# A change to a kernel

A Trainium2 kernel in raw Bass. Each change is traced through the code before it is run; then its result is given, and at the end why.

## The inputs

From the reference program:

~~~python
D_MODEL = 1024
BATCH = 1
SEQ = 1024
DEPTH = 2
N_A = max(1, DEPTH // 2)
N_B = DEPTH - N_A
D_CONV = D_MODEL
CONV_K = 3
N_HEADS = 16
HEAD_DIM = D_MODEL // N_HEADS
D_ATTN = N_HEADS * HEAD_DIM
Q_BLOCK = 128
EPS = 1e-6
DEPTH_2 = 1
CHUNK = 64
POOL_WINDOWS = (2, 4, 8, 16)
N_POOL_GROUPS = len(POOL_WINDOWS)
POOL_GROUP_DIM = D_MODEL // 8
POOL_DIM = N_POOL_GROUPS * POOL_GROUP_DIM
N_HEADS_2 = 8
HEAD_DIM_2 = D_MODEL // 16
V_HEAD_DIM = 2 * HEAD_DIM_2
QK_DIM = N_HEADS_2 * 2 * HEAD_DIM_2
V_DIM = N_HEADS_2 * V_HEAD_DIM
IN_DIM = POOL_DIM + 2 * QK_DIM + V_DIM
D_FF = 4 * D_MODEL
N_BRANCHES = 2
_drawn_inputs = setup_inputs
def setup_inputs(seed=0):
    out = dict(first_inputs(seed))
    for name, value in second_inputs(seed + 1).items():
        if name != "x":
            out[name + "_2"] = value
    return out
def setup_inputs(seed=0):
    import zlib
    import numpy as np
    out = dict(_drawn_inputs(seed))
    spreads = {}
    factors = {'a_mod_b': 3.24,
     'a_norm_g': 3.092,
     'kv_mod_b': 8.0,
     'kv_norm_g': 8.0,
     'b_mod_b': 7.354,
     'b_norm_g': 8.0,
     'g_k_2': 3.519,
     'g_sub_2': 2.973,
     'b_gate_2': 8.0,
     'pool_scale_2': 3.918}
    for name, (base, spread) in spreads.items():
        noise = np.random.default_rng([zlib.crc32(name.encode()), seed]).standard_normal(out[name].shape)
        drawn = base * np.exp(spread * noise) if base else spread * noise
        out[name] = __import__('jax').numpy.asarray(drawn.astype(out[name].dtype))
    for name, factor in factors.items():
        out[name] = (out[name] * factor).astype(out[name].dtype)
    return out
~~~

## The kernel

This version passes the check below. Parts that the changes do not touch are left out, as marked.

~~~python
from contextlib import ExitStack
import numpy as np
import concourse.bass as bass
from concourse import mybir
F32 = mybir.dt.float32
F32R = mybir.dt.float32r
ALU = mybir.AluOpType
ACT = mybir.ActivationFunctionType
AX_X = mybir.AxisListType.X
ds = bass.ds
P = 128
D = 1024
S = 1024
KT = D // P
ST = S // P
HALF = 512
# ... lines 17 to 23 left out
C_KV = C_AOUT + KT
C_QZ = C_KV + 2 * KT
# ... lines 26 to 35 stand in the diff
N_MODS_A = 2 * KT
N_MODS = 8 * KT
# ... lines 38 to 47 left out
NC_ = K_LAM + 4 * HD
POOL_W = (2, 4, 8, 16)
# ... lines 50 to 57 stand in the diff
    USED[_name] = _at
    _at = tuple(x + y for x, y in zip(_at, _k))
_q = USED["qz"]
USED["qz"] = (_q[0] - 1, _q[1] + 1, _q[2])
FILL = {name: KT * n for n, name in enumerate(("a", "kv", "qz", "y", "mix", "ab", "ffn"))}
SCALED = {name: KT * n for n, name in enumerate(("a", "kv", "qz", "mix", "ffn"))}
class Links:
    def __init__(self, eng, sem):
        self.eng, self.sem, self.n = eng, sem, 0
# ... lines 67 to 80 left out
            self.eng.wait_ge(self.sem, self.i * self.per + (self.n + self.k))
def blocks_of(t, g):
# ... lines 83 to 88 stand in the diff
          (7, 5, 0, 0), (9, 3, 0, 0), (10, 2, 0, 4), (18, 2, 0, 0))
B_HALF = {2: 0, 4: 1, 6: 2, 7: 3}
# ... lines 91 to 96 left out
def block_kernel(nc, xt, cb, vecs, consts, mods, wst, out):
    with ExitStack() as ctx:
        def sem(name):
            return ctx.enter_context(nc.semaphore(name))
        at = [nc.sbuf_base]
# ... lines 102 to 109 left out
        HH = place("HH", KT * S, F32R)
        HL = place("HL", KT * S, F32R)
        WR0 = place("WR0", D)
# ... lines 113 to 115 left out
        at[0] = (at[0] + 127) // 128 * 128
# ... lines 117 to 132 left out
        T = [t[:, 0:S] for t in TMP]
# ... lines 134 to 159 left out
        ATL = [nc.alloc_sbuf_tensor_at(f"ATL{i}", [P, 2 * S], F32R, offset=XAT + 8 * S * (2 + i)) for i in range(2)]
        r = [ATT0]
        slots = (ATT0 + 127) // 128 * 128
        STG = {name: [nc.alloc_sbuf_tensor_at(f"STG{name}{i}", [P, S], F32, offset=slots + 4 * S * n)
                      for i, n in enumerate(places)] for name, places in (("y", (6, 8, 10, 11)), ("ab", (0, 2, 4, 6)))}
        r = [ATT0]
# ... lines 166 to 171 stand in the diff
        dSQ, dRS, dP1 = (place("d" + n, S, F32, r) for n in ("SQ", "RS", "P1"))
        dOT = [place(f"dOT{i}", S, F32, r) for i in range(2)]
        dP0 = [place(f"dP0{i}", S, F32, r) for i in range(2)]
        dBIAS = [place(f"dBIAS{i}", S, F32, r) for i in range(2)]
        r = [MOD_AT]
        dBD = place("dBD", P, F32, r)
# ... lines 178 to 183 stand in the diff
            return nc.dram_tensor(name, [KT, P, S], F32, kind="Internal").ap()
        k_hi, k_lo = (scratch(n) for n in ("k_hi", "k_lo"))
        v_hl = nc.dram_tensor("v_hl", [KT, P, 2 * S], F32, kind="Internal").ap()
        y_b, m_p, g_a, y_d, x_b, x_d = (scratch(n) for n in ("y_b", "m_p", "g_a", "y_d", "x_b", "x_d"))
# ... lines 188 to 197 left out
        def row(t, i):
            return t[i] if isinstance(i, int) else t[ds(i, 1)].rearrange("a p c -> (a p) c")
# ... lines 200 to 203 left out
        def vec(name, i=0):
            return col(VEC, i + _V[name])
# ... lines 206 to 211 left out
        ld_w = sem("ld_w")
        w_hi = sem("w_hi")
        w_lo = sem("w_lo")
        chunk_done = sem("chunk_done")
        free = [sem(f"free{p}") for p in range(3)]
# ... lines 217 to 229 left out
        f_lo = sem("f_lo")
# ... lines 231 to 265 left out
        ga_st = sem("ga_st")
# ... lines 267 to 270 left out
        d_lo = sem("d_lo")
# ... lines 272 to 286 left out
        d_av = sem("d_av")
        d_o = sem("d_o")
# ... lines 289 to 294 stand in the diff
        ld_xr = sem("ld_xr")
        x_new = sem("x_new")
# ... lines 297 to 305 stand in the diff
                sp.dma_start(X[:, 2 * g * S:2 * (g + 1) * S], xt[:, 2 * g * S:2 * (g + 1) * S]).then_inc(ld_x[g], 16)
                if g == 0:
                    sp.dma_start(IDF[:, :], consts[:, K_ID:K_ID + P]).then_inc(ld_c, 16)
                    sp.dma_start(T[0][:, 0:P], consts[:, K_TRI:K_TRI + P]).then_inc(ld_c, 16)
            sp.dma_start(WR0[:, :], wst[0]).then_inc(ld_w, 16)
# ... lines 311 to 316 left out
            sp.wait_ge(f_lo, FILL["a"] + KT)
            def load_mod(m):
                sp.wait_ge(mod_done, m)
                sp.dma_start(MR, row(mods, m)).then_inc(ld_mod, 16)
# ... lines 321 to 330 left out
            with sp.Fori(0, KT) as i:
                load_w(2 * i + (C_KV + 3))
                sp.dma_start(row(x_b, i), kt(X, i)).then_inc(st_x, 16)
                sp.wait_ge(free[2], i + (USED["kv"][2] + 1))
                sp.dma_start(row(v_hl, i), VS[:, :].bitcast(F32)).then_inc(st_v, 16)
                load_w(2 * i + (C_KV + 4))
                sp.wait_ge(free[1], i + (USED["kv"][1] + 1))
                sp.dma_start(row(k_hi, i), KSH[:, :].bitcast(F32)).then_inc(st_k, 16)
                sp.dma_start(row(k_lo, i), KSL[:, :].bitcast(F32)).then_inc(st_k, 16)
# ... lines 340 to 347 stand in the diff
            def load_kv(j, par):
                for src, dst in ((k_hi, bKH), (k_lo, bKL), (v_hl, bV)):
                    sp.dma_start(dst[par][:, :].bitcast(F32), row(src, j)).then_inc(b_ld, 16)
            sp.wait_ge(f_lo, FILL["qz"] + KT)
            load_kv(0, 0)
            load_w(C_QZ + 3)
            def attention_b(j, par, first=False):
                load_w(2 * j + (C_QZ + 4))
                if not first:
                    sp.wait_ge(b_o, ST // 2 * j)
                    sp.dma_start(row(y_b, j - 1), bZS[1 - par][:, :]).then_inc(b_st, 16)
# ... lines 359 to 366 left out
            operand_back(y_b, "y")
            sp.wait_ge(b_o, ST // 2 * KT)
            for k in range(KT):
                sp.dma_start(kt(X, k), x_b[k]).then_inc(ld_xr, 16)
            with sp.Fori(0, KT) as c:
# ... lines 372 to 420 stand in the diff
                sp.dma_start(T[n % 2], g_a[n]).then_inc(ab_ld[n % 2], 16)
                sp.dma_start(T[2 + n % 2], m_p[n]).then_inc(ab_ld[n % 2], 16)
                if n < KT - 1:
                    load_w(C_AB + 3 + n)
            with sp.Fori(0, KT) as n:
                load_w(n + (C_WO + 2))
            with sp.Fori(0, FFQ * 2 * KT) as n:
                load_w(n + (C_FF + 2))
            with sp.Fori(0, KT // 2) as i:
                for m in range(2):
                    s = (C_FF + m) % 2
                    sp.wait_ge(free[s], i + (USED["ff"][s] + (2 * FFQ - 1) * KT // 2 + 1))
                    sp.dma_start(row(out, 2 * i + m), kt(X, 2 * i + m)).then_inc(st_out, 16)
            sp.wait_ge(st_out, 16 * KT)
        @block.tensor
        def _(pe):
# ... lines 437 to 442 left out
            def step(c, slot, pair, RH, RL, k, nk=KT, read=None):
                if k == 0:
                    pe.wait_ge(w_hi, c + 1)
                    pe.wait_ge(w_lo, c + 1)
                b = slice(k * P, (k + 1) * P)
                last = mm3(pair * S, WH[slot][:, b], WL[slot][:, b], RH, RL, k, k == 0, k == nk - 1)
                if k == nk - 1:
                    last.then_inc(chunk_done, 1)
                elif read is not None:
                    last.then_inc(read, 1)
            def chunk(c, slot, pair, used, RH=HH, RL=HL, nk=KT, operand=None):
                pe.wait_ge(free[pair], used)
                for k in range(nk):
                    if operand:
                        pe.wait_ge(operand[0], operand[1] + (k + 1))
                    step(c, slot, pair, RH, RL, k, nk)
# ... lines 459 to 471 left out
            def chunks(name, base, n, RH, RL, operand=None, first=0):
                u = USED[name]
                with pe.Fori(first, n // 2) as i:
                    for m in range(2):
                        s = (base + m) % 2
                        chunk(2 * i + (base + m), s, s, i + u[s], RH, RL, operand=operand if m == 0 else None)
# ... lines 478 to 535 left out
            def next_chunk(c, slot, name, k):
                if k == 0:
                    pe.wait_ge(free[0], USED["bout" if name == "y" else name][0])
                pe.wait_ge(f_lo, FILL[name] + k + 1)
                step(c, slot, 0, HH, HL, k)
            u = USED["qz"]
            two_chunks(C_QZ, (0, 1), (0, 1), (u[0] + 1, u[1] - 1), (f_lo, FILL["qz"]))
            def attention_b(j, par, fill=True, first=False):
# ... lines 544 to 597 left out
                def steps(n):
                    nonlocal k
                    for _ in range(n if fill else 0):
                        half, i = k // (3 * KT), k % (3 * KT)
                        ci, c0, kb = half // 2, half % 2 * HALF, i // 3
                        c = 2 * j + (C_QZ + 2 + ci)
                        if i == 0:
                            if not (first and half == 0):
                                pe.wait_ge(b_df, 4 * j + half)
                            if c0 == 0:
                                pe.wait_ge(w_hi, c + 1)
                                pe.wait_ge(w_lo, c + 1)
                        l, rr = ((WH, HH), (WH, HL), (WL, HH))[i % 3]
                        last = pe.matmul(PS[:, 0:HALF], l[ci][:, kb * P:(kb + 1) * P],
                                         rr[:, kb * S + c0:kb * S + c0 + HALF], start=i == 0, stop=i == 3 * KT - 1)
                        if i == 3 * KT - 1:
                            last.then_inc(chunk_done if c0 else b_dn, 1)
                        k += 1
# ... lines 616 to 649 left out
            uu = USED["pool"]
            s0, s1 = C_POOL % 2, (C_POOL + 1) % 2
            two_chunks(C_POOL, (s0, s1), (s0, s1), (uu[s0], uu[s1]), (f_lo, FILL["mix"]))
# ... lines 653 to 659 stand in the diff
            for g in range(4):
# ... lines 661 to 667 left out
                last.then_inc(p_g if g < 3 else chunk_done, 1)
# ... lines 669 to 674 left out
            def group_sums(n):
                pe.wait_ge(d_sq, n)
                for h in (0, HALF):
                    last = pe.matmul(PS[:, h:h + HALF], dBD[:, :], dSQ[:, h:h + HALF], start=True, stop=True)
                last.then_inc(d_ss, 1)
            def turn_values(j, par):
                pe.wait_ge(d_v, j + 1)
                for t in range(ST):
# ... lines 683 to 691 stand in the diff
                chunk(C_QKV2 + n, (C_QKV2 + n) % 2, 0, ud[0] + n)
# ... lines 693 to 696 left out
            def attention_d(j, par, fill=True, first=False):
# ... lines 698 to 707 left out
                def scores(s):
                    n = (s + 1) * P
                    q = slice(s * P, (s + 1) * P)
                    if s == 4 and not first:
                        pe.wait_ge(d_lo, j)
# ... lines 713 to 736 left out
                    value_sum(s % ST, s // 2 % 2, dVH[v], dVL[v]).then_inc(d_av, 1)
# ... lines 738 to 744 stand in the diff
                        step(3 * j + (C_QKV2 + 3 + c), (C_QKV2 + 3 * par + 3 + c) % 2, 0, HH, HL, k % KT)
                        k += 1
                pe.wait_ge(d_split, j + 1)
                for s in range(ST):
# ... lines 749 to 752 left out
                    if s == 2 and not first:
                        output_sums(3 * j + 2)
# ... lines 755 to 784 stand in the diff
            chunks("wo", C_WO, KT, GH, GL, operand=(g_lo, KT))
            sum_squares(5 * KT, T[1])
            u = USED["ff"]
# ... lines 788 to 801 left out
        def _(act):
            links = Links(act, act_link)
            def split_w(c, slot):
                act.wait_ge(ld_w, 16 * c + 16)
                if not (isinstance(c, int) and c == 0):
                    act.wait_ge(chunk_done, c)
                act.activation(WH[slot][:, :], WR0[:, :], ACT.Identity).then_inc(w_hi, 1)
# ... lines 809 to 811 left out
            def fill_hi(name, shift=None, before=None):
                for k in range(KT):
# ... lines 814 to 817 left out
                    act.activation(kt(HH, k), T[2 + k % 2], ACT.Identity, **kw).then_inc(f_hi, 1)
                    if name == "a" and k == 0:
                        split_w1()
            def operand_hi(name, k, own):
                if k < KT - 2:
                    times = (1 + (k % 4 < 2)) * (name == "ab") + k // 4 + 1
                    act.wait_ge(back[k % 4], 16 * times)
                src = STG[name][k % 4] if k < KT - 2 else own[k % 2]
                act.activation(kt(HH, k), src[:, :], ACT.Identity).then_inc(f_hi, 1)
            def split_w1():
                act.wait_ge(ld_w, 32)
                act.activation(WH[1][:, :], WR0[:, :], ACT.Identity).then_inc(w_hi, 1)
            act.wait_ge(ld_cb, 16)
            act.activation(TP, CB, ACT.Sigmoid).then_inc(s_sig, 1)
# ... lines 832 to 848 left out
            with act.Fori(0, KT) as j:
                act.wait_ge(chunk_done, 4 * j + 2)
                act.activation(T[2], PAIR[0], ACT.Identity).then_inc(free[0], 1)
# ... lines 852 to 854 left out
                act.wait_ge(chunk_done, 4 * j + 5)
                act.wait_ge(free[1], 2 * j + 2)
                act.activation(T[2], PAIR[1], ACT.Sigmoid).then_inc(ain_sg, 1)
                split_w(4 * j + 5, 1)
                act.wait_ge(ain_y, j + 1)
                act.activation(kt(GH, j), T[3], ACT.Identity).then_inc(g_hi, 1)
            def squares_of_new(name, base, added, ahead):
                with act.Fori(0, KT // 2) as i:
                    for m in range(2):
# ... lines 864 to 866 left out
                        act.wait_ge(free[s], i + (USED[name][s] + 1))
# ... lines 868 to 876 left out
            def values_hi(i):
                act.wait_ge(chunk_done, 2 * i + (C_KV + 2))
                act.activation(VST[:, :], PAIR[0], ACT.Identity).then_inc(free[0], 1)
# ... lines 880 to 899 left out
            act.wait_ge(chunk_done, C_QZ + 2)
            act.activation(bQH[0][:, :], PAIR[0], ACT.Identity).then_inc(b_qh, 1)
            split_w(C_QZ + 2, 0)
            act.wait_ge(chunk_done, C_QZ + 3)
            act.activation(bZS[0][:, :], PAIR[1], ACT.Sigmoid).then_inc(b_sg, 1)
            def attention_b(j, par, fill=True, first=False):
                def turned(t, h):
# ... lines 907 to 910 left out
                    for g in range(len(GROUP_BLOCKS[t % ST])):
                        bl = blocks_of(t % ST, g)
                        act.wait_ge(b_t, NB * j + (pair_group(t, h, g) + 1))
                        act.activation(at_blocks(ATH[h], t % 2, bl[0], bl[-1] + 1),
                                       turned_blocks(len(bl), turn_bank(t, h, g, not fill)), ACT.Identity).then_inc(b_ath, 1)
                def weigh(t, h):
                    n = (t + 1) * P
                    src = PS[:, (1 + h) * S:(1 + h) * S + n]
                    act.wait_ge(b_s, 2 * ST * j + (2 * t + h + 1))
                    act.activation(bB[t % 2][h][:, 0:n], src, ACT.Sigmoid, scale=HD ** -0.5)
                    act.activation(src, src, ACT.Sigmoid, scale=-HD ** -0.5).then_inc(b_c, 1)
                def lower(t, h):
# ... lines 923 to 928 left out
                    act.activation(bOT[rows, :], PS[other, OB + 2 * h * P:OB + 2 * (h + 1) * P], ACT.Identity).then_inc(b_oc, 1)
                def evict(i):
# ... lines 931 to 933 left out
                    else:
                        act.wait_ge(chunk_done, 2 * j + (C_QZ + 4 + i // 2))
                    if i < 2:
                        act.activation(bQH[1 - par][:, cols], PS[:, 0:HALF], ACT.Identity).then_inc(b_dh, 1)
                    else:
                        if i == 2 and not first:
                            act.wait_ge(b_st, 16 * j)
                        act.activation(bZS[1 - par][:, cols], PS[:, 0:HALF], ACT.Sigmoid).then_inc(b_dh, 1)
# ... lines 942 to 970 left out
            act.wait_ge(f_lo, FILL["y"] + KT)
            with act.Fori(0, KT // 2) as i:
                for m in range(2):
                    s = (C_BOUT + m) % 2
                    split_w(2 * i + (C_BOUT + m + 1), 1 - s)
                    act.wait_ge(free[s], i + (USED["bout"][s] + 1))
                    act.wait_ge(sq_added, 4 * i + (2 * KT + 2 * m))
                    act.activation(T[2], kt(X, 2 * i + m), ACT.Square).then_inc(sq, 1)
                    act.activation(T[3], kt(X, 2 * i + m), ACT.Square, scale=vec("final_g", 2 * i + m)).then_inc(sq, 1)
# ... lines 980 to 989 left out
            for g in range(4):
                c = C_POOL + g
                act.wait_ge(chunk_done, c + 2)
                split_w(c + 2, c % 2)
# ... lines 994 to 1006 stand in the diff
                else:
                    act.wait_ge(chunk_done, C_GRP + 2)
                act.activation(kt(YPH, g), PAIR[g % 2], ACT.Identity, scale=vec("pool_scale", g)).then_inc(p_yh, 1)
            s0, s1 = C_GP % 2, (C_GP + 1) % 2
            with act.Fori(0, KT) as n:
                split_w(2 * n + (C_GP + 1), s1)
                act.wait_ge(chunk_done, 2 * n + (C_GP + 2))
                act.activation(T[1], PAIR[s0], ACT.Sigmoid, bias=vec("b_gate", n)).then_inc(free[s0], 1)
                split_w(2 * n + (C_GP + 2), s0)
                act.wait_ge(free[s1], n + (USED["gp"][s1] + 1))
# ... lines 1017 to 1019 left out
            def squares_d(c, raw, n):
                act.wait_ge(chunk_done, c + 2)
                act.activation(raw[:, :], PAIR[0], ACT.Identity)
                if not (isinstance(n, int) and n == 1):
                    act.wait_ge(d_rs, n - 1)
                act.activation(dSQ[:, :], PAIR[0], ACT.Square).then_inc(d_sq, 1)
# ... lines 1026 to 1034 stand in the diff
            def exp_d(n, sem, count):
                act.wait_ge(sem, count)
                if not (isinstance(n, int) and n == 1):
                    act.wait_ge(d_n, n - 1)
                act.activation(dRS[:, :], dSQ[:, :], ACT.Exp, scale=-0.5).then_inc(d_rs, 1)
            def hi_d(dst, src, n):
                act.wait_ge(d_n, n)
                act.activation(dst[:, :], src[:, :], ACT.Identity).then_inc(d_hi, 1)
            def stage_values(c, par):
                act.wait_ge(chunk_done, c + 2)
                act.activation(dVR[par][:, :], PAIR[0], ACT.Identity).then_inc(d_v, 1)
            act.wait_ge(d_lam, 3)
            for n, (hi, raw) in enumerate(((dQH[0], dQR[0]), (dKH[0], dKR[0]))):
                split_w(C_QKV2 + n + 1, (C_QKV2 + n + 1) % 2)
                squares_d(C_QKV2 + n, raw, n + 1)
                ln_d(n + 1)
                exp_d(n + 1, free[0], ud[0] + n + 1)
# ... lines 1052 to 1057 stand in the diff
                def turned(s, g):
                    if s < 0 and first or g >= len(GROUP_BLOCKS[s % ST]):
# ... lines 1060 to 1064 left out
                    act.activation(at_blocks(ATH[s // 2 % 2], s % 2, bl[0], bl[-1] + 1), turned_blocks(len(bl)),
                                   ACT.Identity).then_inc(d_ath, 1)
                for s in range(ST):
# ... lines 1068 to 1070 left out
                        hi_d(dKH[nxt], dKR[nxt], 3 * j + 4)
                    turned(s - 1, 0)
# ... lines 1073 to 1078 stand in the diff
                        ln_d(3 * j + (3 if s == 4 else 4))
                    w = (s + 1) * P
                    act.wait_ge(d_max, 2 * ST * j + (2 * s + 1))
                    act.activation(dP1[:, 0:w], dP1[:, 0:w], ACT.Exp, bias=SM[:, 3:4], scale=-1.0,
                                   accum_out=SM[:, 5:6]).then_inc(d_exp, 1)
                    act.wait_ge(d_max, 2 * ST * j + (2 * s + 2))
                    act.activation(dP0[s % 2][:, 0:w], dP0[s % 2][:, 0:w], ACT.Exp, bias=SM[:, 2:3], scale=-1.0,
                                   accum_out=SM[:, 4:5]).then_inc(d_exp, 1)
                    if late:
                        turned(s - 1, 1)
# ... lines 1089 to 1096 stand in the diff
                            act.activation(dSQ[:, :], dOT[nxt][:, :], ACT.Square).then_inc(d_sq, 1)
# ... lines 1098 to 1107 stand in the diff
                        split_w(3 * j + (C_QKV2 + 5), (C_QKV2 + 3 * par + 5) % 2)
                    if s == 4:
                        exp_d(3 * j + 3, free[0], used + 2)
                    if s == 5:
                        squares_d(3 * j + (C_QKV2 + 4), dKR[nxt], 3 * j + 4)
                        split_w(3 * j + (C_QKV2 + 6), (C_QKV2 + 3 * par + 6) % 2)
                    if s == 6:
                        exp_d(3 * j + 4, free[0], used + 3)
# ... lines 1116 to 1128 stand in the diff
            with act.Fori(0, (KT - 2) // 2) as i:
# ... lines 1130 to 1141 stand in the diff
            split_w(C_FF + 1, (C_FF + 1) % 2)
            act.wait_ge(ss, 5)
            root(T[0], PAIR[2], TP)
            fill_hi("ffn")
            u = USED["ff"]
            with act.Fori(0, FFQ) as q:
                with act.Fori(0, KT // 2) as i:
                    for m in range(2):
                        s = (C_FF + m) % 2
                        act.wait_ge(chunk_done, 2 * i + 2 * KT * q + (C_FF + m + 2))
                        act.activation(T[m], PAIR[s], ACT.Relu).then_inc(ff_r, 1)
                        split_w(2 * i + 2 * KT * q + (C_FF + m + 2), s)
                        act.wait_ge(free[s], i + KT * q + (u[s] + 1))
                        act.activation(kt(GH, 2 * i + m), T[2 + m], ACT.Identity).then_inc(g_hi, 1)
# ... lines 1156 to 1159 left out
        def _(dve):
# ... lines 1161 to 1167 left out
            def add_square(n, acc, src):
# ... lines 1169 to 1171 left out
                dve.tensor_tensor(acc, acc, src, ALU.add).then_inc(sq_added, 1)
            def fill_lo(name, n_rs, scale, shift=None, before=None):
                for k in range(KT + 1):
                    if k < KT:
# ... lines 1176 to 1179 left out
                        if k >= 2:
                            dve.wait_ge(f_lo, FILL[name] + k - 1)
                        mul_mul(T[2 + k % 2], kt(X, k), scale(k), T[0]).then_inc(ftmp, 1)
                    if k:
                        dve.wait_ge(f_hi, FILL[name] + k)
# ... lines 1185 to 1191 left out
                        lo.then_inc(f_lo, 1)
            def operand_lo(name, k, own):
                dve.wait_ge(f_hi, FILL[name] + k + 1)
                src = STG[name][k % 4] if k < KT - 2 else own[k % 2]
                low(kt(HL, k), src[:, :], kt(HH, k)).then_inc(f_lo, 1)
# ... lines 1197 to 1201 left out
            dve.memset(ONES[:, :], 1.0).then_inc(chunk_done, 1)
# ... lines 1203 to 1382 left out
            for g, w in enumerate(POOL_W):
                c = C_POOL + g
                dve.wait_ge(free[c % 2], USED["pool"][c % 2] + g // 2 + 1)
# ... lines 1386 to 1401 left out
            with dve.Fori(0, KT) as n:
                dve.wait_ge(free[s0], n + (USED["gp"][s0] + 1))
                dve.wait_ge(chunk_done, 2 * n + (C_GP + 3))
                dve.tensor_tensor(T[2], PAIR[s1], T[1], ALU.mult).then_inc(free[s1], 1)
# ... lines 1406 to 1428 left out
            def attention_d(j, par, fill=True, first=False):
# ... lines 1430 to 1437 left out
                def outputs(s):
# ... lines 1439 to 1445 left out
                    dve.tensor_copy(dOT[par if s >= 0 else nxt][:, (t - 1) * P:(t + 1) * P], PS[:, o:o + 2 * P]).then_inc(d_o, 1)
                for s in range(ST):
# ... lines 1448 to 1454 left out
                    bias = dBIAS[par][:, S - n:S]
                    negated(dP1[:, 0:n], PS[:, 2 * S:2 * S + n], bias, SM[:, 3:4]).then_inc(d_max, 1)
                    negated(dP0[s % 2][:, 0:n], PS[:, S:S + n], bias, SM[:, 2:3]).then_inc(d_max, 1)
# ... lines 1458 to 1462 left out
                    late = s in (5, 7)
# ... lines 1464 to 1475 left out
                    if s == 0:
                        dve.wait_ge(d_hi, 3 * j + 3)
                        low(dVL[par][:, :], PAIR[0], dVH[par][:, :]).then_inc(free[0], 1)
# ... lines 1479 to 1497 stand in the diff
            with dve.Fori(0, (KT - 2) // 2) as i:
                links.round(i, 2 * 4 * ST)
                for m in range(2):
                    attention_d(2 * i + (1 + m), 1 - m)
            links.end((KT - 2) // 2)
            attention_d(KT - 1, 1, fill=False)
            for n in range(KT):
                s = n % 2
# ... lines 1506 to 1511 stand in the diff
                dve.wait_ge(g_hi, KT + n + 1)
                low(kt(GL, n), part, kt(GH, n)).then_inc(g_lo, 1)
            dve.wait_ge(ld_xr, 2 * KT * 16)
            new_residual("wo", C_WO, None, 4 * KT)
            fill_lo("ffn", 4, lambda k: vec("ffn_g", k))
            with dve.Fori(0, FFQ) as q:
# ... lines 1518 to 1525 left out
                with dve.Fori(0, KT // 2) as i:
                    for m in range(2):
                        s = (C_FF + m) % 2
                        dve.wait_ge(chunk_done, 2 * i + 2 * KT * q + (C_FF + KT + m + 2))
                        x = kt(X, 2 * i + m)
                        dve.tensor_tensor(x, PAIR[s], x, ALU.add).then_inc(free[s], 1)
        @block.gpsimd
        def _(pool):
            def split_w(c, slot):
                pool.wait_ge(w_hi, c + 1)
                pool.tensor_tensor(WL[slot][:, :], WR0[:, :], WH[slot][:, :].bitcast(F32), ALU.subtract).then_inc(w_lo, 1)
# ... lines 1537 to 1573 left out
            def splits(first, last):
                with pool.Fori(0, (last - first) // 2) as i:
                    for m in range(2):
                        split_w(2 * i + (first + m), (first + m) % 2)
                if (last - first) % 2:
                    split_w(last - 1, (last - 1) % 2)
# ... lines 1580 to 1585 left out
            def attention_d(j, par):
                split_w(3 * j + (C_QKV2 + 4), (C_QKV2 + 3 * par + 4) % 2)
                if not (isinstance(j, int) and j == 0):
                    pool.wait_ge(d_max, 2 * ST * j)
                pool.wait_ge(d_bias, j + 1)
                split_w(3 * j + (C_QKV2 + 5), (C_QKV2 + 3 * par + 5) % 2)
                halve_bias(1 - par)
                split_w(3 * j + (C_QKV2 + 6), (C_QKV2 + 3 * par + 6) % 2)
            attention_d(0, 0)
# ... lines 1595 to 1601 stand in the diff
    a[:, :, :k // P] = w.reshape(k // P, P, n // P, P).transpose(2, 1, 0, 3)
# ... lines 1603 to 1605 left out
def kernel(**inputs):
# ... lines 1607 to 1634 left out
    wst = np.stack(parts)
# ... lines 1636 to 1671 left out
~~~

## The check

Each version is built for the chip and then run in the instruction-level simulator with its race detector on. The run must end, and the outputs must be finite and agree with the reference within bounds. A version can fail by a data race, a semaphore race, a deadlock, NaN or inf, wrong values, a read of memory that it has not written, or a refusal by the build. The simulator fills memory that was never written with NaN and refuses most reads of bytes that still belong to an earlier tile. The race detector takes semaphore waits and drains, with what follows from them, as order. Queue order serves between TensorE's matmuls and transposes, except in the row-tile case below; on another engine it does not order a compute instruction's write after an earlier compute instruction's read, whatever the distance. It also counts as data races, when nothing orders them, two engines on one PSUM bank and 32-partition quadrant, reads included; two matmuls from different row tiles of one tiling mode into one bank and quadrant; and two Pool instructions in which different Q7 cores both read or both write the same 16 partitions, the cores being counted from each operand's start partition. A wait on an engine's compute instruction covers its earlier compute instructions. Most reads of SBUF or PSUM bytes last written under another tensor's name are refused, padding included.

## Change 1, to the kernel above

~~~diff
--- before.py
+++ after.py
@@ -26,10 +26,13 @@
 C_BOUT = C_QZ + 2 * KT
 C_POOL = C_BOUT + KT
 C_GA = C_POOL + 4
-C_GRP = C_GA + KT
+GA_LATE = 3
+GA_FIRST = KT - GA_LATE
+C_GRP = C_GA + GA_FIRST
 C_GP = C_GRP + 1
 C_QKV2 = C_GP + 2 * KT
-C_AB = C_QKV2 + 3 * KT
+C_GA2 = C_QKV2 + 3 * KT
+C_AB = C_GA2 + GA_LATE
 C_WO = C_AB + KT
 C_FF = C_WO + KT
 N_CHUNKS = C_FF + FFQ * 2 * KT
@@ -50,8 +53,8 @@
 PADW = 16
 LAMBDA_INIT = 0.2
 _USES = (("ain", 16, 16, 0), ("aout", 4, 4, 0), ("kv", 8, 8, 8), ("qz", 1, 65, 64),
-         ("bout", 4, 4, 0), ("pool", 2, 2, 0), ("ga", 4, 4, 0), ("gp", 8, 8, 0),
-         ("qkv2", 24, 0, 0), ("ab", 4, 4, 0), ("wo", 4, 4, 0), ("ff", 32, 32, 0))
+         ("bout", 4, 4, 0), ("pool", 2, 2, 0), ("ga", 3, 2, 0), ("gp", 8, 8, 0),
+         ("qkv2", 24 + GA_LATE, 0, 0), ("ab", 4, 4, 0), ("wo", 4, 4, 0), ("ff", 32, 32, 0))
 USED = {}
 _at = (1, 1, 1)
 for _name, *_k in _USES:
@@ -83,6 +86,7 @@
     return range(4 * g, min(t + 1, 4 * g + 4))
 GROUPS = np.cumsum([len(range(0, t + 1, 4)) for t in range(ST)]).tolist()
 NG = GROUPS[-1]
+D_LAST = ((0, 0), (2, 0), (2, 3), (0, 2), (2, 0), (2, 1), (2, 4), (2, 2))
 D_STEPS = (0, 2, 4, 2, 3, 5, 3, 5)
 GROUP_BLOCKS = [[blocks_of(t, g) for g in range(1 + t // 4)] for t in range(ST)]
 B_FILL = ((4, 3, 1, 0), (4, 3, 0, 0), (5, 4, 0, 0), (7, 5, 0, 0),
@@ -166,6 +170,7 @@
         ATT = (ATT0 + 127) // 128 * 128
         dQH, dQL, dKH, dKL, dVH, dVL = ([place(f"d{n}{i}", S, F32R, r) for i in range(2)]
                                         for n in ("QH", "QL", "KH", "KL", "VH", "VL"))
+        GAS = [nc.alloc_sbuf_tensor_at(f"GAS{i}", [P, S], F32, offset=ATT + (8 + 2 * i) * 4 * S) for i in range(2)]
         raw_at = [[ATT + (2 * n + i) * 4 * S for i in range(2)] for n in (1, 3, 5)]
         dQR, dKR, dVR = ([nc.alloc_sbuf_tensor_at(f"d{n}{i}", [P, S], F32, offset=a[i]) for i in range(2)]
                          for n, a in zip(("QR", "KR", "VR"), raw_at))
@@ -178,6 +183,7 @@
         PS = ctx.enter_context(nc.psum_tensor("PS", [P, 8 * HALF], F32))
         PAIR = [PS[:, p * S:(p + 1) * S] for p in range(4)]
         OSUM = (S + HALF, 2 * S + HALF)
+        OSUM_LAST = (2 * S, 2 * S + HALF)
         TB = 3 * S
         OB = 3 * S + HALF
         def scratch(name):
@@ -289,6 +295,7 @@
         d_st = sem("d_st")
         ab_ld = [sem(f"ab_ld{i}") for i in range(2)]
         ab_m = sem("ab_m")
+        ab_sg = sem("ab_sg")
         ff_r = sem("ff_r")
         st_out = sem("st_out")
         st_x = sem("st_x")
@@ -297,9 +304,16 @@
         block = ctx.enter_context(nc.Block())
         @block.sync
         def _(sp):
-            def load_w(c):
+            def load_w(c, at=None):
                 sp.wait_ge(w_lo, c)
-                sp.dma_start(WR0[:, :], row(wst, c)).then_inc(ld_w, 16)
+                sp.dma_start(WR0[:, :], row(wst, c if at is None else at)).then_inc(ld_w, 16)
+            def load_moved(c):
+                if isinstance(c, int) and C_GA2 <= c < C_AB:
+                    load_w(c, c - C_GA2 + C_GA + GA_FIRST)
+                elif isinstance(c, int) and (c < C_GRP or c >= C_AB):
+                    load_w(c)
+                else:
+                    load_w(c, c + GA_LATE)
             sp.dma_start(CB, cb).then_inc(ld_cb, 16)
             sp.dma_start(VEC[:, :], vecs).then_inc(ld_c, 16)
             for g in range(4):
@@ -340,8 +354,8 @@
             sp.wait_ge(st_k, KT * 32 + 32)
             sp.wait_ge(st_v, KT * 16 + 16)
             sp.wait_ge(st_x, KT * 16)
-            def operand_back(src, name):
-                for k in range(KT - 2):
+            def operand_back(src, name, first=0, last=KT - 2):
+                for k in range(first, last):
                     if k >= 4:
                         sp.wait_ge(f_lo, FILL[name] + k - 3)
                     sp.dma_start(STG[name][k % 4][:, :], src[k]).then_inc(back[k % 4], 16)
@@ -372,49 +386,58 @@
                 load_w(c + (C_BOUT + 2))
             with sp.Fori(0, 4) as c:
                 load_w(c + (C_POOL + 2))
-            with sp.Fori(0, KT // 2) as i:
-                for m in range(2):
-                    s = (C_GA + m) % 2
-                    load_w(2 * i + (C_GA + 2 + m))
-                    sp.wait_ge(free[s], i + (USED["ga"][s] + 1))
-                    sp.dma_start(row(g_a, 2 * i + m), T[2]).then_inc(ga_st, 16)
-            load_w(C_GRP + 2)
+            for n in range(GA_FIRST):
+                s = (C_GA + n) % 2
+                load_moved(C_GA + 2 + n)
+                sp.wait_ge(free[s], n // 2 + (USED["ga"][s] + 1))
+                sp.dma_start(g_a[n], T[2]).then_inc(ga_st, 16)
+            load_moved(C_GRP + 2)
             with sp.Fori(0, KT) as n:
-                load_w(2 * n + (C_GP + 2))
-                load_w(2 * n + (C_GP + 3))
+                load_moved(2 * n + (C_GP + 2))
+                load_moved(2 * n + (C_GP + 3))
                 sp.wait_ge(free[(C_GP + 1) % 2], n + (USED["gp"][(C_GP + 1) % 2] + 1))
                 sp.dma_start(row(m_p, n), T[2]).then_inc(gp_st, 16)
                 sp.wait_ge(x_new, n + 1)
                 sp.dma_start(row(x_d, n), kt(X, n)).then_inc(st_x, 16)
             sp.wait_ge(gp_st, 16 * KT)
-            sp.wait_ge(ga_st, 16 * KT)
+            sp.wait_ge(ga_st, 16 * GA_FIRST)
             sp.wait_ge(st_x, 2 * KT * 16)
             sp.dma_start(dBIAS[1][:, :], consts[:, K_DIST:K_DIST + S]).then_inc(d_dist, 16)
             sp.dma_start(dRS[:, 0:4 * HD], consts[:, K_LAM:K_LAM + 4 * HD]).then_inc(d_ld, 16)
             sp.dma_start(dBD[:, :], consts[:, K_BD:K_BD + P]).then_inc(d_st, 16)
             for c in range(3):
-                load_w(C_QKV2 + 2 + c)
+                load_moved(C_QKV2 + 2 + c)
             def store_outputs(j, par, norms):
                 sp.wait_ge(d_n, norms)
                 sp.dma_start(row(y_d, j), dOT[par][:, :]).then_inc(d_st, 16)
             def attention_d(j, par, first=False):
-                load_w(3 * j + (C_QKV2 + 5))
+                load_moved(3 * j + (C_QKV2 + 5))
                 if not first:
                     store_outputs(j - 1, 1 - par, 3 * j + 2)
-                load_w(3 * j + (C_QKV2 + 6))
-                load_w(3 * j + (C_QKV2 + 7))
+                load_moved(3 * j + (C_QKV2 + 6))
+                load_moved(3 * j + (C_QKV2 + 7))
             attention_d(0, 0, first=True)
-            with sp.Fori(0, (KT - 2) // 2) as i:
+            with sp.Fori(0, (KT - 4) // 2) as i:
                 for m in range(2):
                     attention_d(2 * i + (1 + m), 1 - m)
+            for j in (KT - 3, KT - 2):
+                attention_d(j, j % 2)
+            load_moved(C_GA2 + 2)
             sp.wait_ge(d_s, 2 * ST * (KT - 1))
             sp.wait_ge(d_st, 16 * (KT - 2) + 16)
-            operand_back(y_d, "ab")
+            operand_back(y_d, "ab", 0, 4)
+            for n in range(GA_LATE):
+                if n < 2:
+                    load_moved(C_AB + n)
+                sp.wait_ge(free[0], USED["ab"][0] - GA_LATE + n + 1)
+                sp.dma_start(g_a[GA_FIRST + n], GAS[n % 2][:, :]).then_inc(ga_st, 16)
+            operand_back(y_d, "ab", 4)
+            load_w(C_AB + 2)
             sp.wait_ge(d_n, 3 * KT)
             for k in range(KT):
                 sp.dma_start(kt(X, k), x_d[k]).then_inc(ld_xr, 16)
-            load_w(C_AB + 2)
             sp.wait_ge(f_lo, FILL["ab"] + KT)
+            sp.wait_ge(ga_st, 16 * KT)
             for n in range(KT):
                 if n >= 2:
                     sp.wait_ge(g_lo, KT + n - 1)
@@ -653,7 +676,8 @@
             for g in (2, 3):
                 s = (C_POOL + g) % 2
                 chunk(C_POOL + g, s, s, uu[s] + 1)
-            chunks("ga", C_GA, KT, HH, HL)
+            chunks("ga", C_GA, GA_FIRST, HH, HL)
+            chunk(C_GRP - 1, (C_GRP - 1) % 2, (C_GRP - 1) % 2, GA_FIRST // 2 + USED["ga"][(C_GRP - 1) % 2])
             cg = C_GRP
             u = USED["gp"]
             pe.wait_ge(w_lo, cg + 1)
@@ -683,9 +707,9 @@
                     b = slice(t * P, (t + 1) * P)
                     last = pe.transpose(PS[:, b], dVR[par][:, b], IDF[:, :])
                 last.then_inc(d_vt, 1)
-            def output_sums(n):
+            def output_sums(n, at=OSUM):
                 pe.wait_ge(d_sq, n)
-                for h, o in enumerate(OSUM):
+                for h, o in enumerate(at):
                     last = pe.matmul(PS[:, o:o + HALF], ONES[:, :], dSQ[:, h * HALF:(h + 1) * HALF], start=True, stop=True)
                 last.then_inc(d_ss, 1)
             for n in range(3):
@@ -738,7 +762,7 @@
                 k = 0
                 def steps(n):
                     nonlocal k
-                    for _ in range(n if fill else 0):
+                    for _ in range(n):
                         c = k // KT
                         if k % KT == 0:
                             pe.wait_ge(free[0], used + (1 + c))
@@ -755,30 +779,35 @@
                     if fill and s in (4, 6):
                         group_sums(3 * j + (3 if s == 4 else 4))
                     early = 0 if s in (4, 6) else (D_STEPS[s] + 1) // 2
+                    late = D_STEPS[s] - early
+                    if not fill:
+                        early, late = D_LAST[s]
                     steps(early)
-                    if not fill and s >= 3:
-                        next_chunk(C_AB, C_AB % 2, "ab", s - 3)
                     turn(s - 1, 1)
                     values(s - 1)
-                    steps(D_STEPS[s] - early)
+                    steps(late)
                 if fill:
                     return
                 turn(ST - 1, 0)
-                next_chunk(C_AB, C_AB % 2, "ab", ST - 3)
                 turn(ST - 1, 1)
-                next_chunk(C_AB, C_AB % 2, "ab", ST - 2)
                 values(ST - 1)
                 pe.wait_ge(d_max, 2 * ST * KT)
-                output_sums(3 * KT)
+                pe.wait_ge(free[0], USED["ab"][0])
+                for kb in range(KT):
+                    if kb == 2:
+                        output_sums(3 * KT, OSUM_LAST)
+                    pe.wait_ge(f_lo, FILL["ab"] + kb + 1)
+                    step(C_AB, C_AB % 2, 0, HH, HL, kb)
+                    if 1 <= kb <= 5:
+                        step(C_AB + 1, (C_AB + 1) % 2, 1, HH, HL, kb - 1)
+                for kb in range(5, KT):
+                    step(C_AB + 1, (C_AB + 1) % 2, 1, HH, HL, kb)
             attention_d(0, 0, first=True)
             with pe.Fori(0, (KT - 2) // 2) as i:
                 for m in range(2):
                     attention_d(2 * i + (1 + m), 1 - m)
             attention_d(KT - 1, 1, fill=False)
-            next_chunk(C_AB, C_AB % 2, "ab", KT - 1)
             u = USED["ab"]
-            pe.wait_ge(d_lo, KT)
-            chunk(C_AB + 1, (C_AB + 1) % 2, 1, u[1])
             with pe.Fori(1, KT // 2) as i:
                 for m in range(2):
                     chunk(2 * i + (C_AB + m), (C_AB + m) % 2, m, i + u[m])
@@ -994,13 +1023,12 @@
                 act.activation(TP, PAIR[c % 2], ACT.Identity).then_inc(free[c % 2], 1)
                 act.wait_ge(p_mx, g + 2)
                 act.activation(kt(MXH, g), T[3], ACT.Identity).then_inc(p_mh, 1)
-            with act.Fori(0, KT // 2) as i:
-                for m in range(2):
-                    s = (C_GA + m) % 2
-                    act.wait_ge(chunk_done, 2 * i + (C_GA + m + 2))
-                    split_w(2 * i + (C_GA + m + 2), s)
-                    act.activation(T[2], PAIR[s], ACT.Sigmoid, bias=vec("b_gate", 2 * i + (8 + m))).then_inc(free[s], 1)
-                    act.wait_ge(ga_st, 32 * i + 16 * (m + 1))
+            for n in range(GA_FIRST):
+                s = (C_GA + n) % 2
+                act.wait_ge(chunk_done, C_GA + n + 2)
+                split_w(C_GA + n + 2, s)
+                act.activation(T[2], PAIR[s], ACT.Sigmoid, bias=vec("b_gate", 8 + n)).then_inc(free[s], 1)
+                act.wait_ge(ga_st, 16 * (n + 1))
             for g in range(4):
                 if g < 3:
                     act.wait_ge(p_g, g + 1)
@@ -1026,9 +1054,9 @@
             def ln_d(n):
                 act.wait_ge(d_ss, n)
                 act.activation(dSQ[:, :], PAIR[0], ACT.Ln, bias=EPSC[:, 0:1], scale=1.0 / HD).then_inc(free[0], 1)
-            def ln_outputs(n):
+            def ln_outputs(n, at=OSUM):
                 act.wait_ge(d_ss, n)
-                for h, o in enumerate(OSUM):
+                for h, o in enumerate(at):
                     last = act.activation(dSQ[:, h * HALF:(h + 1) * HALF], PS[:, o:o + HALF], ACT.Ln,
                                           bias=EPSC[:, 0:1], scale=1.0 / P)
                 last.then_inc(d_lo, 1)
@@ -1052,6 +1080,11 @@
                 hi_d(hi, raw, n + 1)
             split_w(C_QKV2 + 3, (C_QKV2 + 3) % 2)
             stage_values(C_QKV2 + 2, 0)
+            def stage_gate(n):
+                act.wait_ge(chunk_done, C_GA2 + n + 2)
+                if n == 2:
+                    act.wait_ge(ga_st, 16 * (GA_FIRST + 1))
+                act.activation(GAS[n % 2][:, :], PAIR[0], ACT.Identity).then_inc(free[0], 1)
             def attention_d(j, par, fill=True, first=False):
                 used = 3 * j + (ud[0] + 2)
                 nxt = 1 - par
@@ -1073,6 +1106,11 @@
                     late = s in (5, 7)
                     if not late:
                         turned(s - 1, 1)
+                    if not fill and s == 3:
+                        stage_gate(0)
+                    if not fill and s == 6:
+                        stage_gate(1)
+                        split_w(C_AB, C_AB % 2)
                     if s == 2 and not first:
                         ln_outputs(3 * j + 2)
                     if fill and s in (4, 6):
@@ -1089,8 +1127,7 @@
                     if s == 0:
                         act.wait_ge(d_vt, j + 1)
                         act.activation(dVH[par][:, :], PAIR[0], ACT.Identity).then_inc(d_hi, 1)
-                        if fill:
-                            split_w(3 * j + (C_QKV2 + 4), (C_QKV2 + 3 * par + 4) % 2)
+                        split_w(3 * j + (C_QKV2 + 4), (C_QKV2 + 3 * par + 4) % 2)
                         if not first:
                             act.wait_ge(d_o, ST // 2 * j)
                             act.wait_ge(d_rs, 3 * j + 1)
@@ -1098,10 +1135,8 @@
                     if s == 2 and not first:
                         exp_d(3 * j + 2, d_lo, j)
                     if not fill:
-                        if s >= 2:
-                            operand_hi("ab", s - 2, dOT)
-                        if s == ST - 1:
-                            operand_hi("ab", KT - 2, dOT)
+                        if s == 3:
+                            split_w(C_GA2 + 2, (C_GA2 + 2) % 2)
                         continue
                     if s == 3:
                         squares_d(3 * j + (C_QKV2 + 3), dQR[nxt], 3 * j + 3)
@@ -1116,13 +1151,21 @@
                     if s == 7:
                         stage_values(3 * j + (C_QKV2 + 5), nxt)
                 if not fill:
+                    stage_gate(2)
+                    operand_hi("ab", 0, dOT)
+                    split_w(C_AB + 1, (C_AB + 1) % 2)
                     turned(ST - 1, 0)
                     turned(ST - 1, 1)
+                    operand_hi("ab", 1, dOT)
                     act.wait_ge(d_o, ST // 2 * KT)
                     act.wait_ge(d_rs, 3 * KT - 1)
                     act.activation(dSQ[:, :], dOT[par][:, :], ACT.Square).then_inc(d_sq, 1)
-                    ln_outputs(3 * KT)
+                    for k in range(2, 5):
+                        operand_hi("ab", k, dOT)
+                    ln_outputs(3 * KT, OSUM_LAST)
                     exp_d(3 * KT, d_lo, KT)
+                    for k in range(5, KT - 1):
+                        operand_hi("ab", k, dOT)
                     act.wait_ge(d_n, 3 * KT)
                     operand_hi("ab", KT - 1, dOT)
             attention_d(0, 0, first=True)
@@ -1130,12 +1173,14 @@
                 for m in range(2):
                     attention_d(2 * i + (1 + m), 1 - m)
             attention_d(KT - 1, 1, fill=False)
-            split_w(C_AB + 1, (C_AB + 1) % 2)
             for n in range(KT):
                 c = C_AB + n
                 if n < KT - 1:
                     act.wait_ge(chunk_done, c + 2)
                     split_w(c + 2, c % 2)
+                if n >= GA_FIRST:
+                    act.wait_ge(ab_ld[n % 2], 32 * (n // 2 + 1))
+                    act.activation(T[n % 2], T[n % 2], ACT.Sigmoid, bias=vec("b_gate", 8 + n)).then_inc(ab_sg, 1)
                 act.wait_ge(ab_m, n + 1)
                 act.activation(kt(GH, n), T[2 + n % 2], ACT.Identity).then_inc(g_hi, 1)
             squares_of_new("wo", C_WO, 4 * KT, False)
@@ -1479,19 +1524,19 @@
                     if s == 2 and not first:
                         norm_d(dOT[nxt], GS8[:, 0:1], 3 * j + 2)
                     if not fill:
-                        if s >= 2:
-                            operand_lo("ab", s - 2, dOT)
-                        if s == ST - 1:
-                            operand_lo("ab", KT - 2, dOT)
                         continue
                     if s == 4:
                         norm_d(dQR[nxt], GQ8[:, 0:1], 3 * j + 3)
                     if s == 6:
                         norm_d(dKR[nxt], vec("gk"), 3 * j + 4)
                 if not fill:
+                    operand_lo("ab", 0, dOT)
                     turned(ST - 1, 0)
                     turned(ST - 1, 1)
+                    operand_lo("ab", 1, dOT)
                     outputs(ST - 1)
+                    for k in range(2, KT - 1):
+                        operand_lo("ab", k, dOT)
                     norm_d(dOT[par], GS8[:, 0:1], 3 * KT)
                     operand_lo("ab", KT - 1, dOT)
             attention_d(0, 0, first=True)
@@ -1506,6 +1551,8 @@
                 gate, part = T[n % 2], T[2 + n % 2]
                 dve.wait_ge(chunk_done, C_AB + n + 2)
                 dve.wait_ge(ab_ld[n % 2], 32 * (n // 2 + 1))
+                if n >= GA_FIRST:
+                    dve.wait_ge(ab_sg, n - GA_FIRST + 1)
                 dve.tensor_tensor(gate, PAIR[s], gate, ALU.mult).then_inc(free[s], 1)
                 dve.wait_ge(free[s], USED["ab"][s] + n // 2 + 1)
                 dve.tensor_tensor(part, part, gate, ALU.add).then_inc(ab_m, 1)
@@ -1595,7 +1642,7 @@
             with pool.Fori(0, (KT - 2) // 2) as i:
                 for m in range(2):
                     attention_d(2 * i + (1 + m), 1 - m)
-            splits(C_AB + 1, N_CHUNKS + 2)
+            splits(C_GA2 + 1, N_CHUNKS + 2)
 def _chunks(w):
     k, n = w.shape
     a = np.zeros((n // P, P, KT, P), w.dtype)
~~~

### Trace

1. Hunks in diff order (KT=ST=8):
- Constants: GA_LATE=3, GA_FIRST=5. Taking C_GA as 84: C_GRP=89, C_GP=90, C_QKV2=106, C_GA2=130, C_AB=133 (unchanged).
- `_USES`: ga (3,2), qkv2 27 on pair 0.
- D_LAST is a step table; GAS is two staging tiles in the attention-D area; OSUM_LAST is banks 4 and 5.
- New semaphore ab_sg.
- SP: load_moved, operand_back split, ga as a Python loop of 5, three late stores on ga_st.
- PE: ga 5 chunks, output_sums(at), steps always active, final C_AB and C_AB+1 interleaved.
- ACT: ga loop, stage_gate, moved splits and operand_hi calls, late sigmoid.
- DVE: moved operand_lo calls, ab_sg wait. Pool: splits from C_GA2+1.

2. Do the moved weights reach the right chunk? Original rows are ga 84..91, group 92, gp 93..108, qkv2 109..132. SP's ga loop loads 86, 87, 88 as themselves, 89 from row 92, 90 from 93. Register indices in gp and attention use `c + GA_LATE`; the loop now ends at j=4 (c=125, row 128). For j=5 and 6 the indices are ints: 126..129 map to 129..132, 130 to 89, 131 to 90. Then 132 maps to 91, and 133, 134, 135 to themselves. No chunk is skipped.

3. Slots: ACT's ga loop splits 86..90 into c%2. At j=7, s=0 it splits 131 into (106+3+4)%2=1, at s=3 132 into 0, at s=6 133 into 1, after the loop 134 into 0. Pool reaches 130 at j=6 and continues at 131. These agree.

4. Free counts: USED["ga"]=(36,100), so gp=(39,102), qkv2 pair 0=47, ab=(74,110). PE ga: Fori of 2 rounds covers 84..87, then chunk 88 on pair 0 waits 38; pair 0 ends at 39. At j=7 free[0] starts at 21+49=70, DVE's dVL split makes 71, three stage_gates make 74. That equals the wait `USED["ab"][0]`.

5. Does the group chunk, now after a ga chunk on pair 0 instead of pair 1, still wait for its banks? The inner lines are left out; `u = USED["gp"]` is adjusted. Nothing is concluded from them.

6. D_LAST sums to 2+5+2+2+3+6+4=24 steps. Chunk 130 ends at s=3 late (k=9), 131 at s=6 early (k=16), 132 at s=7 (k=24). Can ACT block PE? At s=3 stage_gate(0) waits for chunk 130, after PE's values(2); ACT's turned(2,·) comes earlier. At s=6 PE finishes 131 before turn(5,1), and ACT's turned(5,1) precedes stage_gate(1). PE's late steps of s=6 need free[0]>=73, given by stage_gate(1), itself not behind them. No cycle appears.

7. GAS placement: placement indices are QH 0,1; QL 2,3; KH 4,5; KL 6,7; VH 8,9; VL 10,11. GAS0 covers dVH0, GAS1 dVL0 and dVR0. j=7 uses par 1. Head 6's last value sums precede chunk 130 on PE, and matmuls complete in order, so `act.wait_ge(chunk_done, C_GA2 + n + 2)` orders those reads. STG["ab"] takes 0, 2, 4, 6, disjoint from both tiles. Readers are only the stores, under the same name.

8. HH/HL: operand_hi("ab",0) follows stage_gate(2), which waits chunk_done>=134, i.e. chunk 132 complete. operand_lo waits f_hi. No early overwrite.

9. SP order: 132 needs w_lo>=132 (ACT s=0). 133 needs split 132 (s=3). 134 needs split 133 (s=6). The third store needs free 74, then operand_back(4..5) needs f_lo of operands 0 and 1. ACT's operand_hi(4) comes after operand 1. Load 135 needs split 134. All reachable.

10. Tail: `pe.wait_ge(d_max, 2 * ST * KT)` clears banks 2..5 for C_AB+1 in pair 1 and for OSUM_LAST. The chunk uses banks 2 and 3, the sums 4 and 5, so dropping the d_lo wait is harmless. PE's kb=2 waits d_sq 24, which ACT issues after operand_hi 1 and d_o; f_lo for k=0,1 comes before DVE's outputs. ln_outputs, then exp, then operands 5 and 6, then norm, then 7: no loop. operand_hi(6) reads dOT[0] after exp_d's d_n>=23.

11. Late gates: g_a[5..7] hold raw values. ACT applies the sigmoid with bias 8+n after ab_ld, and DVE waits ab_sg 1..3. SP waits ga_st>=128 before reloading g_a. Same values as before.

12. GAS0 reuse. Store 0 reads GAS0: `sp.dma_start(g_a[GA_FIRST + n], GAS[n % 2][:, :]).then_inc(ga_st, 16)`, taking ga_st from 80 towards 96. Store 1 reads GAS1 and increments the same semaphore. ACT's stage_gate(2) waits `ga_st, 16 * (GA_FIRST + 1)` = 96, then writes GAS0. Can store 1 be in flight at this wait? SP issues it after w_lo>=134 and free[0]>=73. Both follow from stage_gate(1) and split_w(C_AB), earlier on ACT than the wait at 96. Nothing between the two issues waits on ga_st: the printed SP waits are w_lo and free[0] only. So 80+16 can come from store 1 alone, or from a mix of both.

13. Could the queue order close this? The Trainium skill's DMA page states that two DMAs in flight sharing one semaphore can satisfy a wait before the earlier one has fully landed, that completion is not FIFO per issuing engine, and that one semaphore per in-flight slot is needed. The same-queue order therefore does not close it. The old ga loop was safe: ACT waited 16*(n+1) before each next activation, so one store was in flight. ab_ld and back use a semaphore per slot, and the final 16*KT takes the sum of all. The wait at 96 is the one intermediate count with two possible contributors.

14. Would timing hide it? Store 0 leaves near s=3 and store 1 near s=6, so values would most likely be right. The order is still missing: a wait that different increments can meet, with the GAS0 overwrite behind it. A detector judging order rather than time reports the semaphore race.

15. Weighing: index remapping, counts, banks and the tail are consistent. The one fault is ga_st shared by two unordered stores around ACT's wait at 96. The forecast is a semaphore race, with some chance that the detector treats the two stores as ordered and the kernel passes.

Verdict before the run: it fails with a semaphore race (chance of passing: 35 in 100).

### Result

The version failed with a semaphore race.

~~~text
SemaphoreRace: Activation (I-9380) waits for semaphore $175 ga_st >= 96, which can be met by SP (I-698) (incremented it to 96) and also by SP (I-702) (incremented it to 112): on hardware the wait may pass after either.
~~~

## Trying a fix

Step 12 found it: I-9380 is the wait at 96 in `stage_gate(2)`, I-698 is store 0 from GAS0, I-702 is store 1 from GAS1. A repair must order store 1's increment after store 0's; a wait on SP between the stores does so.

~~~diff
--- before.py
+++ after.py
@@ -431,4 +431,5 @@
                     load_moved(C_AB + n)
                 sp.wait_ge(free[0], USED["ab"][0] - GA_LATE + n + 1)
+                sp.wait_ge(ga_st, 16 * (GA_FIRST + n))
                 sp.dma_start(g_a[GA_FIRST + n], GAS[n % 2][:, :]).then_inc(ga_st, 16)
             operand_back(y_d, "ab", 4)
~~~

SP now waits for 80, 96 and 112 before the three stores, so one late store is in flight at a time and 96 can only mean that store 0 landed. Each wait needs only a store already issued, so no deadlock follows, and no count moves. What remains is a second fault hidden behind the first, most of all in the left-out group lines of step 5 or the rearranged tail; a pass is more likely. Chance of passing: 77 in 100.

The patched version passed the check.

The pass bears out that store 1's increment is now ordered after store 0's, which ACT's wait at 96 counts; the patched version was not run on a chip. The patch cures the fault but adds more order than needed: the wait at 112 also holds store 2 behind store 1, which no count requires, and the wait at 80 repeats an earlier one. The overlap of the late stores is given up. "A repair must order" is too strong: a semaphore per slot would also serve.

## Why change 1 failed

When several DMAs raise one semaphore, an increment that a wait for at least a count did not count is safe only when it is ordered after the wait or after the increments that were counted. Store 1's was ordered after neither. Before the change, ACT waited for each gate store before it wrote `T[2]` again, so one was in flight at a time. On a chip `GAS[0]` could be overwritten while store 0 still reads it (not run).

The trace in hindsight. Step 12 decided it, and step 13 gave the rule and the reason why the old loop was safe. Rechecked and holding: `ga` at (36,100), `ab` at (74,110), 24 steps over the eight entries of `D_LAST`, chunk 130 mapped to row 89. Step 5 rested on left-out lines for the group chunk; the pass of the patched version settles it for the check, along with the slots, banks and tail of steps 3 to 11. The chance that step 15 left, that the detector treats the two stores as ordered, is settled by the message: it does not.

To carry over. When several DMAs raise one semaphore, check for every wait at an intermediate count whether each increment that it does not count is ordered after that wait or after the increments that it counts. If one is ordered after neither, add one of these two orders or put that increment on another semaphore.
